# A change to a kernel

A Trainium2 kernel in raw Bass. Each change is traced through the code before it is run; then its result is given, and at the end why.

## The inputs

From the reference program:

~~~python
D_MODEL = 2048
BATCH = 1
SEQ = 256
DEPTH = 2
EPS = 1e-6
M_WIDTH = D_MODEL // 4
M_HEAD_DIM = 128
M_HEADS = M_WIDTH // M_HEAD_DIM
M_CHUNK = 128
M_CONV = 4
S_WIDTH = D_MODEL // 4
S_GROUP = 16
S_GROUPS = S_WIDTH // S_GROUP
S_STATE = 64
S_DT_MIN = 0.001
S_DT_MAX = 0.1
N_WIDTH = D_MODEL - M_WIDTH - S_WIDTH
N_HEAD_DIM = 128
N_HEADS = N_WIDTH // N_HEAD_DIM
N_KV_HEADS = N_HEADS // 4
CMP_BLOCK = 32
CMP_STRIDE = 16
CMP_HIDDEN = N_HEAD_DIM
SLC_BLOCK = 64
SLC_TOPK = 16
WINDOW = 512
Q_BLOCK = 128
ROPE_THETA = 10000.0
NEG_INF = -1e30
FORCED_SCORE = 1e9
D_FF = ((8 * D_MODEL // 3 + 127) // 128) * 128
FFN_CONV = 3
PROJ_SIZES = (2 * M_WIDTH, M_WIDTH, M_WIDTH, M_HEADS, M_HEADS, S_WIDTH, N_WIDTH, 6 * N_KV_HEADS * N_HEAD_DIM, 3 * N_HEADS)
D_PROJ = 4 * M_WIDTH + 2 * M_HEADS + S_WIDTH + N_WIDTH + 6 * N_KV_HEADS * N_HEAD_DIM + 3 * N_HEADS
kernel_name = "hybrid_mlstm_s5_nsa_trunk"
~~~

The reference program's inputs, by name, type and shape:

~~~text
x: float32 [1, 256, 2048]
c: float32 [1, 2048]
positions: int32 [1, 256]
w_ada: float32 [2, 2048, 12288]
b_ada: float32 [2, 12288]
g_pre_mix: float32 [2, 2048]
g_post_mix: float32 [2, 2048]
g_pre_ffn: float32 [2, 2048]
g_post_ffn: float32 [2, 2048]
w_in: float32 [2, 2048, 5152]
w_out: float32 [2, 2048, 2048]
m_conv_w: float32 [2, 4, 1024]
m_conv_b: float32 [2, 1024]
m_i_bias: float32 [2, 4]
m_f_bias: float32 [2, 4]
m_norm_g: float32 [2, 4, 128]
s_lam_re: float32 [2, 32, 64]
s_lam_im: float32 [2, 32, 64]
s_log_dt: float32 [2, 32]
s_b_re: float32 [2, 32, 64, 16]
s_b_im: float32 [2, 32, 64, 16]
s_c_re: float32 [2, 32, 16, 64]
s_c_im: float32 [2, 32, 16, 64]
s_d: float32 [2, 512]
s_w_glu: float32 [2, 512, 512]
s_b_glu: float32 [2, 512]
n_cmp_pos: float32 [2, 2, 32, 128]
n_cmp_w1: float32 [2, 2, 4096, 128]
n_cmp_w2: float32 [2, 2, 128, 128]
f_w_up: float32 [2, 2048, 11008]
f_conv_w: float32 [2, 3, 5504]
f_conv_b: float32 [2, 5504]
f_w_down: float32 [2, 5504, 2048]
~~~

## The kernel

This version passes the check below. Parts that the changes do not touch are left out, as marked.

~~~python
import numpy as np
import concourse.bass as bass
from concourse import mybir
from concourse.alu_op_type import AluOpType as ALU
from contextlib import ExitStack
F32 = mybir.dt.float32
F32R = mybir.dt.float32r
I32 = mybir.dt.int32
ACT = mybir.ActivationFunctionType
AX = mybir.AxisListType
P = 128
D, SEQ, DEPTH = 2048, 256, 2
EPS = 1e-6
KT = D // P
TT = SEQ // P
HD = 128
MH = 4
S_GROUPS, S_STATE, S_GROUP = 32, 64, 16
ST = S_GROUPS * S_STATE // P
UT = S_GROUPS * S_GROUP // P
SQ = ST // UT
SC = 2 * S_GROUP
NH, NKV = 8, 2
GQ = NH // NKV
CB, CS = 32, 16
NC = SEQ // CS - 1
DFF = ((8 * D // 3 + 127) // 128) * 128
FT = DFF // P
SCALE = float(HD) ** -0.5
NEG = -1e30
TWO_PI = 6.283185307179586
TURN = 1.0 / TWO_PI
MAGIC = 12582912.0
PI_1, PI_2 = 6.28125, 0.0019350051879882812
PI_3 = TWO_PI - PI_1 - PI_2
PI_IN = 3.1415925
TWO_PI_IN = 6.283185
CH = KT * P // 2
KH = KT // 2
RING = 5
SPLIT = 4
AHEAD = SPLIT
C_IN = 0
C_GATES = 80
C_CMP = 82
N_CMP = 8
C_OUT = C_CMP + N_CMP
C_UP = C_OUT + 2 * KT
C_DOWN = C_UP + 4 * FT
CHUNKS = C_DOWN + 2 * FT
NSPLIT = CHUNKS - N_CMP
BODY = 20
assert CHUNKS % RING == 0 and CHUNKS % SPLIT == 0 and BODY % RING == 0 and BODY % SPLIT == 0
CYCLES = CHUNKS // RING
G_I, G_F, G_N = 0, 32, 64
NXS = KT + FT
FREE = 5
T_O, T_U, T_Q, T_KV, T_QK, T_V = 0, 4, 8, 16, 28, 36
NPROJ = 40
T_KC, T_VC, T_KS, T_VS, T_KW, T_VW = (T_KV + 2 * j for j in range(6))
W_S5 = NPROJ
NMIX = 56
UC = 1024
UNITS = 6 * D // UC
UG = UC // P
UCH = KT
ASLOT = 4
A_OFF, _o = {}, 0
for _name, _w in (("g_pre_mix", KT), ("g_post_mix", KT), ("g_pre_ffn", KT), ("g_post_ffn", KT), ("m_conv_w", 32),
                  ("m_conv_b", 8), ("m_norm_g", 4), ("s_d", 4), ("s_b_glu", 4), ("lam_re", ST), ("lam_im", ST),
                  ("log_dt", ST), ("f_conv_w", 3 * FT), ("f_conv_b", FT), ("i_bias", 1), ("f_bias", 1),
                  ("cmp_pos", 2 * CB), ("s_b_re", UT * P), ("s_b_im", UT * P), ("s_c_re", ST * SC),
                  ("s_c_im", ST * SC), ("cmp_w2", 2 * P)):
    A_OFF[_name] = (_o, _w)
    _o += _w
A_W = _o
K_OFF, _o = {}, 0
for _name, _w in (("ident", P), ("ones", P), ("rot", P), ("mask", 2 * P), ("mask_t", P), ("cmp_mask", TT * NC),
                  ("cmp_valid", TT * NC), ("sel", MH * P), ("steps", SEQ), ("inv_freq", 1), ("half_pi", 1), ("eps", 1),
# ... lines 80 to 82 left out
K_W = _o
def trunk(nc, x, c_cols, pos, consts, aux_d, ada_d, ada_b, glu_d, stream, out):
    with ExitStack() as ctx:
        def sb(name, shape, dt=F32):
            return ctx.enter_context(nc.sbuf_tensor(name, shape, dt))
        xs = sb("xs", [P, TT, D])
        scratch = sb("scratch", [P, 2 * KT * SEQ])
        at = nc.sbuf_base - 2 * KT * SEQ * 4
        hT_hi = nc.alloc_sbuf_tensor_at("hT_hi", [P, KT, SEQ], F32R, offset=at, align_bytes=32)
        hT_lo = nc.alloc_sbuf_tensor_at("hT_lo", [P, KT, SEQ], F32R, offset=at + KT * SEQ * 4,
                                        align_bytes=32)
        mix = sb("mix", [P, NMIX, SEQ])
        ring = sb("ring", [P, RING, CH])
        w_hi = sb("w_hi", [P, SPLIT, CH], F32R)
        at_hi = nc.sbuf_base - SPLIT * CH * 4
# ... lines 98 to 100 left out
        x_lo = sb("x_lo", [P, 2, SEQ], F32R)
        ada_w = sb("ada_w", [P, ASLOT, UC])
        spare_hi = nc.alloc_sbuf_tensor_at("spare_hi", [P, SPLIT, CH], F32, offset=at_hi, align_bytes=32)
        spare_lo = nc.alloc_sbuf_tensor_at("spare_lo", [P, SPLIT, CH], F32, offset=at_lo, align_bytes=32)
        ada_acc = sb("ada_acc", [P, 2, UC])
        gt_row = scratch[:, 3 * D:4 * D]
        aux = sb("aux", [P, A_W])
# ... lines 108 to 113 left out
        gg = sb("gg", [P, KT])
        cs = sb("cs", [P, KT])
        craw = sb("craw", [P, KT])
        stat = sb("stat", [P, 8])
# ... lines 118 to 122 left out
        att_s = sb("att_s", [P, 2, 16])
        sg24 = sb("sg24", [3 * NH, SEQ])
        ps = ctx.enter_context(nc.psum_tensor("ps", [P, 8, 512], F32))
        def A(name, a=None, b=None, p=P):
            o, w = A_OFF[name]
            return aux[0:p, o + (a or 0):o + (w if b is None else b)]
        def K(name, a=None, b=None, p=P):
            o, w = K_OFF[name]
            return cst[0:p, o + (a or 0):o + (w if b is None else b)]
        ident, ones = K("ident"), K("ones")
        class Signal:
            def __init__(self, name, per_layer=None):
                self.sem = ctx.enter_context(nc.semaphore(name))
                self.per_layer = per_layer
                self.given = 0
            def by(self, ins, n=1):
                self.given += n
                ins.then_inc(self.sem, n)
                return ins
            def wait(self, eng, l, k):
                eng.wait_ge(self.sem, l * self.per_layer + k)
            def chain(self, eng, l, ins):
                self.by(ins)
                self.wait(eng, l, self.given)
        def sem(name):
            return ctx.enter_context(nc.semaphore(name))
        cst_in, x_in, c_in, pos_in = sem("cst_in"), sem("x_in"), sem("c_in"), sem("pos_in")
        aux_in = sem("aux_in")
        ring_full = [sem(f"ring_full{s}") for s in range(RING)]
        ada_full = [sem(f"ada_full{s}") for s in range(ASLOT)]
        glu_in = sem("glu_in")
        out_done = [sem(f"out_done{t}") for t in range(TT)]
        w_used = sem("w_used")
        hi_ready = sem("hi_ready")
        raw_free = sem("raw_free")
        xhi_ready, xlo_ready = sem("xhi_ready"), sem("xlo_ready")
        acc_zero, acc_bias = sem("acc_zero"), sem("acc_bias")
        ada_step = sem("ada_step")
        ada_red = sem("ada_red")
        mod_ready = sem("mod_ready")
        cs_ready, rope_dve, rope_act = sem("cs_ready"), sem("rope_dve"), sem("rope_act")
        rms_act = Signal("rms_act", 8)
        rstd = Signal("rstd", 8)
        dve = Signal("dve", DVE_STEPS)
        act = Signal("act", ACT_STEPS)
        x_ready = Signal("x_ready", 4)
        xn_ready = Signal("xn_ready", 4)
        h_tr = Signal("h_tr", 16)
        modA_ready = Signal("modA_ready", 2)
        h_hi = Signal("h_hi", 2 * KT)
        h_tmp = Signal("h_tmp", 2 * (8 - len(H_BY_ACT)))
        h_lo = Signal("h_lo", 16)
        gg_ready = Signal("gg_ready", 2)
        gt_mm = Signal("gt_mm", 2)
        gt_ready = Signal("gt_ready", 2)
        in_ev = sem("in_ev")
        gate_ev = Signal("gate_ev", 3)
        s5_pd, s5_pa = Signal("s5_pd", 5), Signal("s5_pa", 4)
        s5_ph = Signal("s5_ph", 2 * UT)
        s5_nf1, s5_nf = Signal("s5_nf1", 2 * UT), Signal("s5_nf", UT)
        s5_ai = Signal("s5_ai", 2 * UT)
        s5_tab = Signal("s5_tab", UT)
        s5_b = Signal("s5_b", ST // 2)
        s5_h = Signal("s5_h", ST // 2)
        s5_bv = Signal("s5_bv", ST // 2)
        s5_c = Signal("s5_c", ST // 2)
        s5_y = Signal("s5_y", UT)
        s5_g = Signal("s5_g", UT)
        glu_mm, glu_z, glu_y = Signal("glu_mm", 2), Signal("glu_z", 4), Signal("glu_y", 1)
        rp_mm, rp_ev, rp_t, rp_d = (Signal(n, 7) for n in ("rp_mm", "rp_ev", "rp_t", "rp_d"))
        vt_mm, vt_ev = Signal("vt_mm", 5), Signal("vt_ev", 5)
        blk_ready = Signal("blk_ready", 2)
        ch_g, cc_mm, cc_ev = Signal("ch_g", 2), Signal("cc_mm", 1), Signal("cc_ev", 2)
        ITEMS = [(g, qt, kind) for g in range(NKV) for qt in range(TT) for kind in range(3)]
        NI = len(ITEMS)
# ... lines 198 to 209 left out
        m_hsq = Signal("m_hsq", 2)
        ff_tap, ff_conv, ff_gelu, ff_mul = sem("ff_tap"), sem("ff_conv"), sem("ff_gelu"), sem("ff_mul")
        every = [v for v in list(locals().values()) if isinstance(v, Signal)]
        S5T = mix[:, W_S5:W_S5 + 16, :]
        s5_pt = S5T[:, 0:4, :]
        spare_t = scratch[:, D:2 * D].rearrange("p (a b) -> p a b", b=SEQ)
        s5_S = (S5T[:, 8:12, :], spare_t[:, 0:4, :])
        s5_C = (S5T[:, 12:16, :], spare_t[:, 4:8, :])
        def s5_phase(u):
            return s5_pt if u == 0 else spare_hi[:, u - 1, :].rearrange("p (a b) -> p a b", b=SEQ)
        def s5_hb(q, part):
            return spare_lo[:, q % 2, part * 2 * SEQ:(part + 1) * 2 * SEQ]
        SP5 = lambda i: s5p[:, i, :]
        xn = mix[:, 0:KT, :].rearrange("p a b -> p (a b)").rearrange("p (t d) -> p t d", t=TT)
        hflat = scratch[:, 0:2 * D]
        h_t = mix[:, KT:2 * KT, :]
        junk = h_t.rearrange("p a b -> p (a b)").rearrange("p (t d) -> p t d", t=TT)
        glu_w = spare_lo[:, 2:4, :].rearrange("p a b -> p (a b)")
        def mtile(t):
            return mix[:, t, :] if isinstance(t, int) else mix[:, bass.ds(t, 1), :].rearrange("p a b -> p (a b)")
        psf = ps[:, :, :].rearrange("p a b -> p (a b)")
        pr = hflat[:, 0:2048].rearrange("p (b h s) -> p b h s", b=2, h=GQ)
        pt = hflat[:, 2048:3072].rearrange("p (s n) -> p s n", s=2)
        vtok = S5T[:, 0:4, :].rearrange("p a b -> p (a b)").rearrange("p (a h s e) -> p a h s e", a=2, h=2, s=2)
        blk = scratch[:, 0:2 * CB * 2 * NC].rearrange(
            "p (v s h j) -> p v s h j", v=2, s=CB, h=2)
        hid = hflat[:, 3072:3072 + 60].rearrange("p (v n) -> p v n", v=2)
        kcT = hflat[:, 3136:3136 + 30]
        vct = hflat[0:NC, 3200:3200 + 256].rearrange("p (h e) -> p h e", h=2)
        def rp_buf(n):
            return spare_hi[:, 3, (n % 2) * 2 * SEQ:(n % 2 + 1) * 2 * SEQ].rearrange("p (a b) -> p a b", a=2)
        vm = S5T[:, 12:16, :].rearrange("p a b -> p (a b)").rearrange("p (c h e) -> p c h e", c=2, h=MH)
        def m_buf(i):
            return S5T[:, 2 * i:2 * i + 2, :].rearrange("p a b -> p (a b)")
        m_dt = [hflat[:, 512 * i:512 * i + 512] for i in range(2)]
        m_swb = [hflat[:, 1024 + 512 * i:1536 + 512 * i] for i in range(2)]
        m_kwb, m_C, m_n, m_qib = (hflat[:, 2048 + 512 * i:2560 + 512 * i] for i in range(4))
        def m_cv(i):
            return scratch[:, i * SEQ:(i + 1) * SEQ]
        m_tap = spare_hi[:, 0, :].rearrange("p (a b) -> p a b", b=SEQ)
        m_hb, m_tb = m_buf(0), m_buf(1)
        m_e1, m_e2 = m_buf(2), m_buf(3)
        block = ctx.enter_context(nc.Block())
        @block.sync
        def _(sp):
            sp.dma_start(cst[:, :], consts[:, :]).then_inc(cst_in, 16)
            sp.dma_start(xs[:, :, :], x.rearrange("b (t p) d -> p (b t) d", p=P)).then_inc(x_in, 16)
            sp.wait_ge(ada_step, 3 * UCH)
            for s in range(RING):
                sp.dma_start(ring[:, s, :], stream[s, :, :]).then_inc(ring_full[s], 16)
            with sp.Fori(1, DEPTH * CYCLES) as cyc:
                for s in range(RING):
                    at = sp.snap(cyc * RING + s)
                    sp.wait_ge(raw_free, cyc * RING + (s - RING + 1))
                    sp.dma_start(ring[:, s, :], stream[bass.ds(at, 1), :, :].rearrange("a p n -> p (a n)")
                                 ).then_inc(ring_full[s], 16)
            for t in range(TT):
                x_ready.wait(sp, DEPTH - 1, 3 + t)
                sp.dma_start(out[0, t * P:(t + 1) * P, :], xs[:, t, :]).then_inc(out_done[t], 16)
            for t in range(TT):
                sp.wait_ge(out_done[t], 16)
        @block.gpsimd
        def _(pool):
            def wait(sem_, value):
                value = value if isinstance(value, int) else pool.to_reg(value)
                pool.wait_ge(c_in, 16)
                pool.wait_ge(sem_, value)
            def unit(u, a, red):
                if not isinstance(u, int):
                    u = nc.s_assert_within(u, 0, DEPTH * UNITS - 1)
                if not isinstance(red, int) or red > 0:
                    wait(ada_red, red)
                pool.memset(ada_acc[:, a, :], 0.0).then_inc(acc_zero, 1)
                wait(acc_zero, u + 1)
                pool.dma_start(ada_acc[0:1, a, :], ada_b[bass.ds(u, 1), :]).then_inc(acc_bias, 16)
                for j in range(UCH):
                    s = j % ASLOT
                    if not isinstance(u, int) or UCH * u + j >= ASLOT:
                        wait(ada_step, UCH * u + (j - ASLOT + 1))
                    pool.dma_start(ada_w[:, s, :],
                                   ada_d[bass.ds(u * UCH + j, 1), :, :].rearrange("a p n -> p (a n)")).then_inc(ada_full[s], 16)
            pool.dma_start(craw[:, :], c_cols[:, :]).then_inc(c_in, 16)
            pool.dma_start(posi[:, :], pos[:, :]).then_inc(pos_in, 16)
            pool.dma_start(aux[:, :], aux_d[0, :, :]).then_inc(aux_in, 16)
            for u in range(4):
                unit(u, u % 2, u - 1)
            with pool.Fori(0, DEPTH) as l:
                with pool.Fori(0, 2) as i:
                    u = l * UNITS + i * 2
                    unit(u + 4, 0, u + 4)
                    unit(u + 5, 1, u + 4)
                def whole_turns(u):
                    for n, (b, first) in enumerate(((s5_S[u % 2], 1), (s5_C[u % 2], 2))):
                        wait(s5_ph.sem, l * s5_ph.per_layer + 2 * u + first)
                        s5_nf1.by(pool.tensor_scalar(b, b, -MAGIC, None, ALU.add, ALU.bypass))
                        wait(s5_nf1.sem, l * s5_nf1.per_layer + 2 * u + n + 1)
                        w = pool.tensor_tensor(b, b, s5_phase(u), ALU.subtract)
                    s5_nf.by(w)
                whole_turns(0)
                wait(w_used, l * CHUNKS + C_CMP)
                pool.dma_start(glu_w, glu_d[bass.ds(l, 1), :, :].rearrange("a p n -> p (a n)")).then_inc(glu_in, 16)
                rc = rope_c[:, :].unsqueeze(1).to_broadcast([P, 2, SEQ])
                rs = rope_s[:, :].unsqueeze(1).to_broadcast([P, 2, SEQ])
                def rope(n):
                    t = ROPE_TILES[n]
                    x2 = mix[:, t:t + 2, :]
                    wait(rp_ev.sem, l * 7 + n + 1)
                    pool.tensor_tensor(rp_buf(n), rp_buf(n), rs, ALU.mult)
                    rp_t.by(pool.tensor_tensor(x2, x2, rc, ALU.mult))
                    wait(rp_t.sem, l * 7 + n + 1)
                    rp_d.by(pool.tensor_tensor(x2, x2, rp_buf(n), ALU.add))
                def blocks(kv):
                    wait(rp_d.sem, l * 7 + 1)
                    for h in range(NKV):
                        x3 = mix[:, (T_KC, T_VC)[kv] + h, :].rearrange("p (n s) -> p s n", s=CS)
                        for hf in range(2):
                            o = A_OFF["cmp_pos"][0] + kv * CB + hf * CS
                            e = aux[:, o:o + CS].unsqueeze(2).to_broadcast([P, CS, NC])
                            b = pool.tensor_tensor(blk[:, kv, hf * CS:(hf + 1) * CS, h, :], x3[:, :, hf:hf + NC], e,
                                                   ALU.add)
                    blk_ready.by(b)
                rope(0)
# ... lines 332 to 339 left out
                for n in (4, 5, 6):
                    rope(n)
                wait(s5_h.sem, l * s5_h.per_layer + 6)
                cw, cb = A_OFF["m_conv_w"][0], A_OFF["m_conv_b"][0]
                keys = S5T[:, 8:12, :]
# ... lines 345 to 348 left out
                for j in (1, 2, 3):
                    wait(mc_p.sem, l * mc_p.per_layer + mc_p.given)
                    for i in range(4):
                        at_ = cw + 4 * (4 + i) + 3 - j
                        mc_p.by(pool.tensor_scalar(m_tap[:, i, j:SEQ], mix[:, T_QK + 4 + i, 0:SEQ - j],
                                                   aux[:, at_:at_ + 1], None, ALU.mult, ALU.bypass))
                    wait(mc_p.sem, l * mc_p.per_layer + mc_p.given)
                    mc_p.by(pool.tensor_tensor(keys[:, :, j:SEQ], keys[:, :, j:SEQ], m_tap[:, :, j:SEQ], ALU.add))
                for a in range(2):
                    unit(l * UNITS + (8 + a), a, l * UNITS + (7 + a))
                with pool.Fori(0, 2) as i:
                    unit(l * UNITS + 10 + i, 0, l * UNITS + 10 + i)
                with pool.If(l < DEPTH - 1):
                    with pool.Fori(2, 6) as i:
                        unit(l * UNITS + 10 + i, 0, l * UNITS + 10 + i)
                    nxt = nc.s_assert_within(l + 1, 1, DEPTH - 1)
                    wait(w_used, l * CHUNKS + C_DOWN + 1)
                    pool.dma_start(aux[:, :], aux_d[bass.ds(nxt, 1), :, :].rearrange("a p n -> p (a n)")
                                   ).then_inc(aux_in, 16)
        @block.tensor
        def _(pe):
            def full(c, cyc):
                pe.wait_ge(ring_full[c % RING], cyc * 16 + 16)
            def split_ready(n):
                pe.wait_ge(raw_free, n + 1)
            def reduce_unit(u, a, free, bank=7, col=0):
                if not isinstance(free, int) or free > 0:
                    pe.wait_ge(mod_ready, free)
                pe.wait_ge(ada_step, u * UCH + UCH)
                for k in range(UG):
                    m = pe.matmul(ps[:, bank, col + k:col + k + 1], ada_acc[:, a, k * P:(k + 1) * P], ones[:, 0:1], start=True, stop=True)
                m.then_inc(ada_red, 1)
            def norm_transposes(l, n):
                for t in range(TT):
                    xn_ready.wait(pe, l, 2 * n + t + 1)
                    for b in range(8):
                        for k in range(2):
                            m = pe.transpose(ps[:, b, k * SEQ + t * P:k * SEQ + (t + 1) * P],
                                             xn[:, t, (2 * b + k) * P:(2 * b + k + 1) * P], ident)
                        if t == TT - 1:
                            h_tr.by(m)
            def proj(n, c, bank, col=0, wait_ev=None, h_part=None):
                for half in range(2):
                    split_ready(n + half)
                    if wait_ev is not None and half == 0:
                        pe.wait_ge(*wait_ev)
                    if h_part is not None:
                        h_part(half)
                    s = (c + half) % SPLIT
                    for kk in range(KH):
                        k = half * KH + kk
                        ks = slice(kk * P, (kk + 1) * P)
                        for p, (w, h) in enumerate(((w_hi, hT_hi), (w_hi, hT_lo), (w_lo, hT_hi))):
                            m = pe.matmul(ps[:, bank, col:col + SEQ], w[:, s, ks], h[:, k, :],
                                          start=k == 0 and p == 0, stop=k == KT - 1 and p == 2)
                    m.then_inc(w_used, 1)
            def gate_rows(l, n):
                gg_ready.wait(pe, l, n + 1)
                for k in range(KT):
                    m = pe.matmul(ps[:, k // 4, (k % 4) * P:(k % 4 + 1) * P], gg[:, k:k + 1].to_broadcast([P, P]),
                                  ident, start=True, stop=True)
                gt_mm.by(m)
            def to_tokens(n, x0, c, k, last):
                xs_ = k % 2
                pe.wait_ge(xlo_ready, x0 + 1)
                for half in range(2):
                    split_ready(n + half)
                    s = (c + half) % SPLIT
                    for t in range(TT):
                        ts_ = slice(t * P, (t + 1) * P)
                        for p, (xx, w) in enumerate(((x_hi, w_hi), (x_hi, w_lo), (x_lo, w_hi))):
                            for b in range(2):
                                m = pe.matmul(ps[:, 4 * t + 2 * half + b, :], xx[:, xs_, ts_], w[:, s, b * 512:(b + 1) * 512],
                                              start=k == 0 and p == 0, stop=last and p == 2)
                    m.then_inc(w_used, 1)
            pe.wait_ge(cst_in, 16)
            for u in range(4):
                reduce_unit(u, u % 2, u)
            with pe.Fori(0, DEPTH) as l:
                norm_transposes(l, 0)
                with pe.Fori(0, 2) as i:
                    for s in range(BODY):
                        c = 2 * s
# ... lines 432 to 434 left out
                        if s in ADA_IN_PE:
                            a = ADA_IN_PE.index(s)
                            u = l * UNITS + i * 2 + (4 + a)
                            reduce_unit(u, a, u)
                proj(l * CHUNKS + C_GATES, C_GATES, 5)
# ... lines 440 to 443 left out
                def s5_in(q):
                    ut = q // 2
                    if q >= 1:
                        s5_bv.wait(pe, l, q)
                    for part, name in ((0, "s_b_re"), (1, "s_b_im")):
                        for half in range(2):
                            r = SC * (2 * (q % 2) + half)
                            o = A_OFF[name][0] + ut * P
                            m = pe.matmul(ps[:, 2 * part + half, 0:SEQ], aux[r:r + SC, o:o + P],
                                          mix[r:r + SC, T_U + ut, :], start=True, stop=True)
                    s5_b.by(m)
                def rotated(n):
                    if n >= 2:
                        rp_ev.wait(pe, l, n - 1)
                    t = ROPE_TILES[n]
                    rp_mm.by(pe.matmul(ps[:, 4 + n % 2, :], K("rot"), mix[:, t:t + 2, :], start=True, stop=True))
                def compress(i):
                    v, qr = i // 4, i % 4
                    if qr == 0:
                        blk_ready.wait(pe, l, v + 1)
                    c = C_CMP + i
                    full(c, l * CYCLES + c // RING)
                    for j in range(8):
                        pos_i = 8 * qr + j
                        m = pe.matmul(ps[:, 7, 64 * v:64 * v + 30], ring[:, c % RING, j * P:(j + 1) * P],
                                      blk[:, v, pos_i, :, :], start=pos_i == 0, stop=pos_i == CB - 1)
                    m.then_inc(w_used, 1)
# ... lines 471 to 474 left out
                for q in range(ST // 2):
# ... lines 476 to 480 left out
                    s5_h.wait(pe, l, q + 1)
                    if q % 2 == 0 and ut >= 1:
                        s5_y.wait(pe, l, ut)
                    for half in range(2):
# ... lines 485 to 621 left out
                for a in range(2):
                    reduce_unit(l * UNITS + (8 + a), a, l * UNITS + 8, 0, a * UG)
                pe.wait_ge(mod_ready, l * UNITS + 10)
                norm_transposes(l, 1)
                def up(i, k):
                    for col in range(2):
                        c = C_UP + 4 * k + 2 * col
                        proj(l * CHUNKS + i * BODY + c, c, k, col * SEQ,
                             (ff_mul, l * (FREE + FT) + i * 5 + (k + 1)) if col == 0 else None,
                             (lambda half: h_lo.wait(pe, l, 12 + 4 * half)) if k == col == 0 else None)
# ... lines 632 to 644 left out
                def down(i, k, peeled=False, last=False):
                    c = C_DOWN + 2 * k
                    to_tokens(l * CHUNKS + i * BODY + c, l * NXS + i * 10 + (KT + k), c, k if peeled else k + 2, last)
# ... lines 648 to 655 left out
        def _(s):
            s.wait_ge(c_in, 16)
            s.activation(cs[:, :], craw[:, :], ACT.Silu).then_inc(cs_ready, 1)
            for n, dst in enumerate((rope_s, rope_c)):
                s.wait_ge(rope_dve, ROPE_STEPS[n])
                s.activation(dst[:, :], mix[:, 2 + n, :], ACT.Sin).then_inc(rope_act, 1)
            s.wait_ge(x_in, 16)
            def apart(sem_, value):
                value = value if isinstance(value, int) else s.to_reg(value)
                s.wait_ge(c_in, 16)
                s.wait_ge(sem_, value)
            with s.Fori(0, DEPTH) as l:
                def w_head(c, i=0, used=True):
                    s.wait_ge(ring_full[c % RING], l * (CYCLES * 16) + i * (BODY // RING * 16) + (c // RING * 16 + 16))
                    if used:
                        s.wait_ge(w_used, l * CHUNKS + i * BODY + (c - SPLIT + 1))
                    s.activation(w_hi[:, c % SPLIT, :], ring[:, c % RING, :], ACT.Copy).then_inc(hi_ready, 1)
                def x_head(k, t, used=None):
                    src = mtile(t)
                    if used is not None:
                        apart(w_used, used)
                    s.activation(x_hi[:, k % 2, :], src, ACT.Copy).then_inc(xhi_ready, 1)
                def rms(n, src):
                    for t in range(TT):
                        if n == 2:
                            x_ready.wait(s, l, t + 1)
                        rms_act.by(s.activation(junk[:, t, :], src(t), ACT.Square, accum_out=stat[:, t:t + 1]))
                        rms_act.wait(s, l, 2 * n + t + 1)
                        rstd.by(s.activation(stat[:, 2 + t:3 + t], stat[:, t:t + 1], ACT.Sqrt, bias=K("eps"),
                                             scale=1.0 / D))
                def h_evac(n):
                    modA_ready.wait(s, l, n + 1)
                    for b in range(8):
                        h_tr.wait(s, l, 8 * n + b + 1)
                        for k in (2 * b, 2 * b + 1):
                            src = ps[:, b, k % 2 * SEQ:(k % 2 + 1) * SEQ]
                            if b in H_BY_ACT:
                                s.activation(h_t[:, k, :], src, ACT.Identity, bias=mod[:, 1, k:k + 1],
                                             scale=modA[:, k:k + 1])
                            h_hi.by(s.activation(hT_hi[:, k, :], src, ACT.Identity, bias=mod[:, 1, k:k + 1],
                                                 scale=modA[:, k:k + 1]))
                def gt_evac(n):
                    gt_mm.wait(s, l, n + 1)
                    gt_ready.by(s.activation(gt_row[:, :], psf[:, 0:D], ACT.Copy))
# ... lines 700 to 704 left out
                def in_tile(i, k, dst, head=True):
                    s.wait_ge(w_used, l * CHUNKS + i * (2 * BODY) + (2 * k + 2))
                    s.activation(dst, ps[:, k % 5, 0:SEQ], ACT.Copy).then_inc(in_ev, 1)
                    if head:
                        for c in (2 * k + AHEAD, 2 * k + AHEAD + 1):
                            w_head(c, i * 2)
                def phases(u):
                    ph, sn, co = s5_phase(u), s5_S[u % 2], s5_C[u % 2]
                    for j in range(SQ):
                        m = s.activation(ph[:, j, :], K("steps"), ACT.Copy, scale=s5p[:, 10, SQ * u + j:SQ * u + j + 1])
                    s5_ai.by(m)
                    s5_ai.wait(s, l, 2 * u + 1)
                    s5_ph.by(s.activation(sn, ph, ACT.Identity, bias=K("magic")))
                    s5_ai.by(s.activation(co, ph, ACT.Identity, bias=K("quarter")))
                    s5_ai.wait(s, l, 2 * u + 2)
                    s5_ph.by(s.activation(co, co, ACT.Identity, bias=K("magic")))
                for k in range(BODY):
                    in_tile(0, k, mix[:, k + T_U, :])
# ... lines 723 to 735 left out
                s.wait_ge(w_used, l * CHUNKS + C_CMP)
                gate_ev.by(s.activation(rows[:, 0, :], ps[G_I:G_I + MH, 5, 0:SEQ], ACT.Identity, bias=A("i_bias", p=4)))
                gate_ev.by(s.activation(rows[:, 1, :], ps[G_F:G_F + MH, 5, 0:SEQ], ACT.Identity, bias=A("f_bias", p=4)))
                gate_ev.by(s.activation(sg24[:, :], ps[G_N:G_N + 3 * NH, 5, 0:SEQ], ACT.Sigmoid))
                gt_evac(0)
                def tables(u):
                    s5_nf.wait(s, l, u + 1)
                    s.activation(s5_S[u % 2], s5_S[u % 2], ACT.Sin, scale=-TWO_PI_IN)
                    s5_tab.by(s.activation(s5_C[u % 2], s5_C[u % 2], ACT.Sin, scale=-TWO_PI_IN, bias=K("half_pi")))
                def rotated(n):
                    rp_mm.wait(s, l, n + 1)
                    if n >= 2:
                        rp_d.wait(s, l, n - 1)
                    rp_ev.by(s.activation(rp_buf(n), ps[:, 4 + n % 2, :].rearrange("p (a b) -> p a b", a=2), ACT.Copy))
# ... lines 750 to 754 left out
                act.chain(s, l, s.activation(rows[:, 2, :], rows[:, 2, :], ACT.Exp, scale=-1.0))
                mg_a.by(s.activation(rows[:, 2, :], rows[:, 2, :], ACT.Ln, bias=1.0))
                for u in range(UT):
                    if u + 1 < UT:
# ... lines 759 to 778 left out
                for n in range(4):
# ... lines 780 to 782 left out
                    glu_z.by(s.activation(S5T[:, 4 + n, :], ps[:, 4 + n // 2, (n % 2) * SEQ:(n % 2 + 1) * SEQ], ACT.Sigmoid,
                                          bias=aux[:, o + n:o + n + 1]))
                vt_mm.wait(s, l, 5)
                vt_ev.by(s.activation(gates_t[:, :, :], ps[:, 6, 0:64].rearrange("p (t n) -> p t n", t=2)[:, :, 0:24],
                                      ACT.Copy))
                mg_d.wait(s, l, 2)
                m_row.by(s.activation(rows[:, 0, :], rows[:, 5, :], ACT.Exp, scale=-1.0))
                m_row.by(s.activation(rows[:, 2, P:SEQ], rows[:, 4, P:SEQ], ACT.Exp, scale=-1.0, bias=rcol[:, 0:1]))
                mc_p.wait(s, l, 19)
                mc_a.by(s.activation(mix[:, T_QK + 4:T_QK + 8, :], S5T[:, 8:12, :], ACT.Silu))
# ... lines 793 to 801 left out
                def exps(n):
                    g, qt, kind = ITEMS[n]
                    nk = NC if kind == 0 else (qt + 1) * P
                    ns_m.wait(s, l, n + 1)
                    for h in range(GQ):
                        e = s.activation(pr[:, n % 2, h, 0:nk], pr[:, n % 2, h, 0:nk], ACT.Exp,
                                         bias=att_s[:, n % 2, h:h + 1], accum_out=att_s[:, n % 2, 4 + h:5 + h])
                    ns_e.by(e)
                exps(0)
# ... lines 811 to 826 left out
                for ck in range(2):
# ... lines 828 to 837 left out
                    m_ss.wait(s, l, ck + 1)
                    m_rs.by(s.activation(m_e2, ps[:, 2, :], ACT.Sqrt, bias=K("eps"), scale=1.0 / HD))
                m_out.wait(s, l, 2)
                glu_y.wait(s, l, 1)
# ... lines 842 to 850 left out
                rms(1, lambda t: psf[:, t * D:(t + 1) * D])
                rms(2, lambda t: xs[:, t, :])
                h_evac(1)
                wo, bo = A_OFF["f_conv_w"][0], A_OFF["f_conv_b"][0]
                def gelu(i, k):
                    t = mtile(i * 5 + k)
                    apart(ff_conv, (l * FT + i * 5 + k) * 2 + 2)
                    s.activation(t, t, ACT.Gelu_apprx_tanh).then_inc(ff_gelu, 1)
                def tap(i, k):
                    t = i * 5 + k
                    w = aux[:, bass.ds(t * 3 + (wo + 2), 1)]
                    b = aux[:, bass.ds(t + bo, 1)]
                    apart(w_used, l * CHUNKS + i * BODY + (C_UP + 4 * k + 4))
                    s.activation(mtile(t), ps[:, k, 0:SEQ], ACT.Identity, scale=w, bias=b).then_inc(ff_tap, 1)
                def up(i, k, first=False):
                    c = C_UP + 4 * k + AHEAD
                    w_head(c, i)
                    if not first:
                        gelu(i, k - 1)
                    for j in (1, 2, 3):
                        w_head(c + j, i)
                    tap(i, k)
                for k in range(5):
                    up(0, k, k == 0)
                with s.Fori(1, 8) as i:
                    for k in range(5):
                        up(i, k)
# ... lines 878 to 884 left out
                def down(i, k, head=True):
                    c = C_DOWN + 2 * k + AHEAD
                    if head:
                        w_head(c, i)
                        w_head(c + 1, i)
                        x_head(k, i * 10 + (k + 2), l * CHUNKS + i * BODY + (C_DOWN + 2 * k + 2))
                with s.Fori(0, 4) as i:
                    for k in range(10):
                        down(i, k)
                down(4, 0)
                s.wait_ge(w_used, (l + 1) * CHUNKS)
                rms(3, lambda t: psf[:, t * D:(t + 1) * D])
                x_ready.wait(s, l, 4)
        @block.vector
        def _(v):
            def tt(o, a, b, op):
                return v.tensor_tensor(o, a, b, op)
            def ts(o, a, s1, s2, op0, op1):
                return v.tensor_scalar(o, a, s1, s2, op0, op1)
            def stt(o, a, s, b, op0, op1):
                return v.scalar_tensor_tensor(o, a, s, b, op0, op1)
            def reduced_angle(step, src, k, r, shifted, scratch):
                step(ts(k, src, TURN, MAGIC, ALU.mult, ALU.add))
                step(ts(k, k, -MAGIC, None, ALU.add, ALU.bypass))
                step(stt(r, k, -PI_1, src, ALU.mult, ALU.add))
                step(stt(r, k, -PI_2, r, ALU.mult, ALU.add))
                step(stt(r, k, -PI_3, r, ALU.mult, ALU.add))
                step(ts(r, r, PI_IN, -PI_IN, ALU.min, ALU.max))
                step(ts(shifted, r, TWO_PI / 4, None, ALU.add, ALU.bypass))
                step(ts(scratch, shifted, PI_IN, -TWO_PI, ALU.is_gt, ALU.mult))
                step(tt(shifted, shifted, scratch, ALU.add))
                step(ts(shifted, shifted, PI_IN, -PI_IN, ALU.min, ALU.max))
            done = [0]
            def pro(ins):
                done[0] += 1
                ins.then_inc(rope_dve, 1)
                v.wait_ge(rope_dve, done[0])
            v.wait_ge(cst_in, 16)
            v.wait_ge(pos_in, 16)
            pro(v.tensor_copy(mix[:, 0, :], posi[:, :]))
            pro(ts(mix[:, 0, :], mix[:, 0, :], K("inv_freq"), None, ALU.mult, ALU.bypass))
            reduced_angle(pro, mix[:, 0, :], mix[:, 1, :], mix[:, 2, :], mix[:, 3, :], mix[:, 4, :])
            assert done[0] == ROPE_STEPS[1]
            v.wait_ge(cs_ready, 1)
            def ada_chunk(u, j, a=0):
                if j == 0:
                    v.wait_ge(acc_bias, u * 16 + 16)
                v.wait_ge(ada_full[j % ASLOT], u * (UCH // ASLOT * 16) + (16 * (j // ASLOT) + 16))
                if j:
                    v.wait_ge(ada_step, u * UCH + j)
                stt(ada_acc[:, a, :], ada_w[:, j % ASLOT, :], cs[:, j:j + 1], ada_acc[:, a, :], ALU.mult,
                    ALU.add).then_inc(ada_step, 1)
            def ada_finish(u, col):
                v.wait_ge(ada_red, u + 1)
                v.tensor_copy(col, ps[:, 7, 0:UG]).then_inc(mod_ready, 1)
            modf = mod[:, :, :].rearrange("p a b -> p (a b)")
            with v.Fori(0, 2) as i:
                for a in range(2):
                    for j in range(UCH):
                        ada_chunk(i * 2 + a, j, a)
                for a in range(2):
                    ada_finish(i * 2 + a, modf[:, bass.ds(i * (2 * UG) + (2 + a) * UG, UG)])
            v.wait_ge(x_in, 16)
            v.wait_ge(rope_act, 2)
            with v.Fori(0, DEPTH) as l:
                step = lambda ins: dve.chain(v, l, ins)
                def norm_in(n, gain):
                    v.wait_ge(mod_ready, l * UNITS + (4 if n == 0 else 10))
                    modA_ready.by(stt(modA[:, :], mod[:, 2, :], 1.0, A(gain), ALU.add, ALU.mult))
                    for t in range(TT):
                        rstd.wait(v, l, 4 * n + t + 1)
                        step(v.reciprocal(stat[:, 4 + t:5 + t], stat[:, 2 + t:3 + t]))
                        xn_ready.by(ts(xn[:, t, :], xs[:, t, :], stat[:, 4 + t:5 + t], None, ALU.mult, ALU.bypass))
                    modA_ready.wait(v, l, n + 1)
                    for b in range(8):
                        h_hi.wait(v, l, KT * n + 2 * b + 2)
                        if b not in H_BY_ACT:
                            for k in (2 * b, 2 * b + 1):
                                w = ts(h_t[:, k, :], ps[:, b, k % 2 * SEQ:(k % 2 + 1) * SEQ], modA[:, k:k + 1],
                                       mod[:, 1, k:k + 1], ALU.mult, ALU.add)
                            h_tmp.by(w)
                            h_tmp.wait(v, l, h_tmp.given)
                        h_lo.by(tt(hT_lo[:, 2 * b:2 * b + 2, :], h_t[:, 2 * b:2 * b + 2, :],
                                   hT_hi[:, 2 * b:2 * b + 2, :].bitcast(F32), ALU.subtract))
                def w_rest(c, i=0):
                    v.wait_ge(hi_ready, l * NSPLIT + i * BODY + (c + 1 - (N_CMP if c >= C_OUT else 0)))
                    tt(w_lo[:, c % SPLIT, :], ring[:, c % RING, :], w_hi[:, c % SPLIT, :].bitcast(F32),
                       ALU.subtract).then_inc(raw_free, 1)
                def x_rest(k, t, n):
                    v.wait_ge(xhi_ready, n + 1)
                    tt(x_lo[:, k % 2, :], mtile(t), x_hi[:, k % 2, :].bitcast(F32), ALU.subtract).then_inc(xlo_ready, 1)
                def residual(n):
                    gt_ready.wait(v, l, n + 1)
                    for t in range(TT):
                        rstd.wait(v, l, 4 * n + 2 + t + 1)
                        step(v.reciprocal(stat[:, 6 + t:7 + t], stat[:, 2 + t:3 + t]))
                        tmp = mix[:, 0:8, :].rearrange("p a b -> p (a b)")
                        step(stt(tmp, psf[:, t * D:(t + 1) * D], stat[:, 6 + t:7 + t], gt_row[:, :], ALU.mult, ALU.mult))
                        x_ready.by(tt(xs[:, t, :], xs[:, t, :], tmp, ALU.add))
                        x_ready.wait(v, l, 2 * n + t + 1)
                def gate_gain(n, gain):
                    gg_ready.by(tt(gg[:, :], mod[:, 0, :], A(gain), ALU.mult))
# ... lines 987 to 990 left out
                def s5_first():
                    s5_pa.wait(v, l, 1)
                    s5_pd.by(tt(SP5(1), A("lam_re"), SP5(0), ALU.mult))
                    step(tt(SP5(3), A("lam_im"), SP5(0), ALU.mult))
                    reduced_angle(step, SP5(3), SP5(4), SP5(5), SP5(6), SP5(9))
                    s5_pd.by(ts(SP5(10), SP5(5), TURN, None, ALU.mult, ALU.bypass))
                    s5_pd.by(tt(SP5(11), A("lam_re"), A("lam_re"), ALU.mult))
                    step(tt(SP5(12), A("lam_im"), A("lam_im"), ALU.mult))
                    step(tt(SP5(11), SP5(11), SP5(12), ALU.add))
                    dve.by(v.reciprocal(SP5(11), SP5(11)))
                def s5_second():
# ... lines 1002 to 1024 left out
                    s5_pd.by(tt(cr, b5[0], b5[1], ALU.subtract))
                    s5_pd.by(stt(ci, b5[2], -1.0, b5[3], ALU.mult, ALU.subtract))
                with v.Fori(0, 2) as i:
                    for k in range(BODY):
                        if k < BODY - 1:
                            for c in (2 * k + AHEAD, 2 * k + AHEAD + 1):
                                w_rest(c, i * 2)
                        else:
                            with v.If(i < 1):
                                for c in (2 * k + AHEAD, 2 * k + AHEAD + 1):
                                    w_rest(c, i * 2)
                        for j in range(2 * UCH * k // ADA_STEPS, 2 * UCH * (k + 1) // ADA_STEPS):
                            if j < 2 * UCH:
                                ada_chunk(l * UNITS + i * 2 + (4 + j // UCH), j % UCH, j // UCH)
                        if k in (3, 8):
                            with v.If(i < 1):
                                s5_first() if k == 3 else s5_second()
                        if k - 1 in ADA_IN_PE:
                            a = ADA_IN_PE.index(k - 1)
                            ada_finish(l * UNITS + i * 2 + (4 + a), modf[:, bass.ds((i * 2 + a) * UG, UG)])
                v.wait_ge(mod_ready, l * UNITS + 8)
                gate_gain(0, "g_post_mix")
                pv = S5T[:, 0:8, :].rearrange("p a b -> p (a b)").rearrange("p (i n) -> p i n", i=4)
                fl = lambda a: a.rearrange("p a b -> p (a b)")
                two = lambda a: a.rearrange("p (a b) -> p a b", a=2)
                def s5_out(u):
                    s5_c.wait(v, l, 2 * u + 2)
                    o = A_OFF["s_d"][0] + u
                    s5_y.by(stt(mix[:, T_U + u, :], mix[:, T_U + u, :], aux[:, o:o + 1], ps[:, 6, 0:SEQ],
                                ALU.mult, ALU.add))
                for q in range(ST // 2):
# ... lines 1056 to 1070 left out
                    step(tt(t1, t3, t2, ALU.subtract))
                    if hq == 0 and u:
                        s5_out(u - 1)
                    for half in range(2):
# ... lines 1075 to 1104 left out
                for ck in range(2):
                    cs_ = slice(ck * P, (ck + 1) * P)
                    step(v.tensor_tensor_scan(rows[:, 4, cs_], rows[:, 3, cs_], rows[:, 3, cs_],
                                              rcol[:, 0:1] if ck else 0.0, ALU.max, ALU.max))
                    step(tt(rows[:, 5, cs_], rows[:, 7, cs_], rows[:, 4, cs_], ALU.add))
                    if ck == 0:
# ... lines 1111 to 1113 left out
                for i in range(4):
# ... lines 1115 to 1118 left out
                    for j in (1, 2, 3):
                        (step if j < 3 else mc_d.by)(
                            stt(dst[:, j:SEQ], src[:, 0:SEQ - j], wj(3 - j), dst[:, j:SEQ], ALU.mult, ALU.add))
                glu_z.wait(v, l, 4)
                glu_y.by(tt(mix[:, T_U:T_U + 4, :], mix[:, T_U:T_U + 4, :], S5T[:, 4:8, :], ALU.mult))
                mc_a.wait(v, l, 2)
                def masked(n):
# ... lines 1126 to 1135 left out
                    else:
                        s3 = ps[:, b:b + 2, :].rearrange("p a (c s) -> p (a c) s", c=2)[:, :, 0:nk]
                        m3 = K("mask", (1 - qt) * P, 2 * P)
                    step(stt(p3, s3, SCALE, m3.unsqueeze(1).to_broadcast([P, GQ, nk]), ALU.mult, ALU.add))
                    ns_m.by(v.tensor_reduce(att_s[:, n % 2, 0:4], p3, AX.X, ALU.max, negate=True))
                def weighted(n):
                    g, qt, kind = ITEMS[n]
# ... lines 1143 to 1207 left out
                residual(0)
                v.wait_ge(ada_red, l * UNITS + 10)
                v.tensor_copy(modf[:, 4 * UG:6 * UG], ps[:, 0, 0:2 * UG]).then_inc(mod_ready, 2)
                norm_in(1, "g_pre_ffn")
                v.sem_inc(ff_mul, FREE)
                wo = A_OFF["f_conv_w"][0]
                def conv(i, k):
                    t = i * 5 + k
                    g = mtile(t)
                    w = aux[:, wo + 3 * t:wo + 3 * t + 3] if isinstance(t, int) else aux[:, bass.ds(t * 3 + wo, 3)]
                    a = ps[:, k, 0:SEQ]
                    v.wait_ge(ff_tap, l * FT + i * 5 + (k + 1))
                    for j in (1, 2):
                        if j == 2:
                            v.wait_ge(ff_conv, (l * FT + i * 5 + k) * 2 + 1)
                        stt(g[:, j:SEQ], a[:, 0:SEQ - j], w[:, 2 - j:3 - j], g[:, j:SEQ], ALU.mult,
                            ALU.add).then_inc(ff_conv, 1)
                def gated(i, k):
                    g = mtile(i * 5 + k)
                    v.wait_ge(ff_gelu, l * FT + i * 5 + (k + 1))
                    tt(g, g, ps[:, k % 5, SEQ:2 * SEQ], ALU.mult).then_inc(ff_mul, 1)
# ... lines 1229 to 1259 left out
                def down(i, k):
                    c = C_DOWN + 2 * k + AHEAD
                    w_rest(c, i)
                    w_rest(c + 1, i)
                    x_rest(k, i * 10 + (k + 2), l * NXS + i * 10 + (KT + k + 2))
# ... lines 1265 to 1271 left out
ROPE_TILES = [T_KC, T_KS, T_KW, T_Q, T_Q + 2, T_Q + 4, T_Q + 6]
ROPE_STEPS = (8, 12)
DVE_STEPS, ACT_STEPS = 165, 2
H_BY_ACT = (2, 5, 7)
ADA_STEPS, ADA_IN_PE = 18, (10, 18)
def _columns(a, n):
    return a.reshape(a.shape[0], n, P).transpose(0, 2, 1)
def _weights(i):
    out = np.empty((DEPTH, CHUNKS, P, CH), np.float32)
    def columns(w, c0, n):
        w = w[:, :, c0:c0 + n * P].reshape(DEPTH, 2, KH, P, n, P)
        return w.transpose(0, 4, 1, 3, 2, 5).reshape(DEPTH, 2 * n, P, CH)
    def rows(w, n):
        return w.reshape(DEPTH, n, P, 2, CH).transpose(0, 1, 3, 2, 4).reshape(DEPTH, 2 * n, P, CH)
    w_in = i["w_in"]
    at = 0
# ... lines 1288 to 1303 left out
    def put(name, a):
        o, w = A_OFF[name]
        out[:, :a.shape[1], o:o + w] = a.reshape(DEPTH, a.shape[1], w)
# ... lines 1307 to 1333 left out
    def put(name, a, rows=P):
        o, w = K_OFF[name]
        out[:rows, o:o + w] = np.asarray(a).reshape(rows, w)
# ... lines 1337 to 1357 left out
def kernel(**inputs):
# ... lines 1359 to 1375 left out
    args = [nc.dram_tensor(k, a.shape, mybir.dt.from_np(a.dtype), kind="ExternalInput").ap() for k, a in arrays.items()]
    args.append(nc.dram_tensor("out", (1, SEQ, D), F32, kind="ExternalOutput").ap())
# ... lines 1378 to 1381 left out
~~~

## The check

Each version is built for the chip and then run in the instruction-level simulator with its race detector on. The run must end, and the outputs must be finite and agree with the reference within bounds. A version can fail by a data race, a semaphore race, a deadlock, NaN or inf, wrong values, a read of memory that it has not written, or a refusal by the build. The simulator fills memory that was never written with NaN and refuses most reads of bytes that still belong to an earlier tile.

## Change 1, to the kernel above

~~~diff
--- before.py
+++ after.py
@@ -40,6 +40,7 @@
 RING = 5
 SPLIT = 4
 AHEAD = SPLIT
+HEAD_UNITS, HEAD_SLOTS = 4, 9
 C_IN = 0
 C_GATES = 80
 C_CMP = 82
@@ -156,6 +157,7 @@
         hi_ready = sem("hi_ready")
         raw_free = sem("raw_free")
         xhi_ready, xlo_ready = sem("xhi_ready"), sem("xlo_ready")
+        head_full = [sem(f"head_full{s}") for s in range(HEAD_SLOTS)]
         acc_zero, acc_bias = sem("acc_zero"), sem("acc_bias")
         ada_step = sem("ada_step")
         ada_red = sem("ada_red")
@@ -249,13 +251,21 @@
         m_tap = spare_hi[:, 0, :].rearrange("p (a b) -> p a b", b=SEQ)
         m_hb, m_tb = m_buf(0), m_buf(1)
         m_e1, m_e2 = m_buf(2), m_buf(3)
+        def head_slot(n):
+            n = n % HEAD_SLOTS
+            return ring[:, n, :] if n < RING else ada_w[:, n - RING, :]
         block = ctx.enter_context(nc.Block())
         @block.sync
         def _(sp):
             sp.dma_start(cst[:, :], consts[:, :]).then_inc(cst_in, 16)
-            sp.dma_start(xs[:, :, :], x.rearrange("b (t p) d -> p (b t) d", p=P)).then_inc(x_in, 16)
-            sp.wait_ge(ada_step, 3 * UCH)
+            for n in range(HEAD_UNITS * UCH):
+                if n >= HEAD_SLOTS:
+                    sp.wait_ge(ada_step, n - HEAD_SLOTS + 1)
+                sp.dma_start(head_slot(n), ada_d[n, :, :]).then_inc(head_full[n % HEAD_SLOTS], 16)
+                if n == 2 * HEAD_SLOTS:
+                    sp.dma_start(xs[:, :, :], x.rearrange("b (t p) d -> p (b t) d", p=P)).then_inc(x_in, 16)
             for s in range(RING):
+                sp.wait_ge(ada_step, max(n for n in range(HEAD_UNITS * UCH) if n % HEAD_SLOTS == s) + 1)
                 sp.dma_start(ring[:, s, :], stream[s, :, :]).then_inc(ring_full[s], 16)
             with sp.Fori(1, DEPTH * CYCLES) as cyc:
                 for s in range(RING):
@@ -274,7 +284,7 @@
                 value = value if isinstance(value, int) else pool.to_reg(value)
                 pool.wait_ge(c_in, 16)
                 pool.wait_ge(sem_, value)
-            def unit(u, a, red):
+            def bias(u, a, red):
                 if not isinstance(u, int):
                     u = nc.s_assert_within(u, 0, DEPTH * UNITS - 1)
                 if not isinstance(red, int) or red > 0:
@@ -282,6 +292,10 @@
                 pool.memset(ada_acc[:, a, :], 0.0).then_inc(acc_zero, 1)
                 wait(acc_zero, u + 1)
                 pool.dma_start(ada_acc[0:1, a, :], ada_b[bass.ds(u, 1), :]).then_inc(acc_bias, 16)
+            def unit(u, a, red):
+                bias(u, a, red)
+                if not isinstance(u, int):
+                    u = nc.s_assert_within(u, 0, DEPTH * UNITS - 1)
                 for j in range(UCH):
                     s = j % ASLOT
                     if not isinstance(u, int) or UCH * u + j >= ASLOT:
@@ -291,8 +305,8 @@
             pool.dma_start(craw[:, :], c_cols[:, :]).then_inc(c_in, 16)
             pool.dma_start(posi[:, :], pos[:, :]).then_inc(pos_in, 16)
             pool.dma_start(aux[:, :], aux_d[0, :, :]).then_inc(aux_in, 16)
-            for u in range(4):
-                unit(u, u % 2, u - 1)
+            for u in range(HEAD_UNITS):
+                bias(u, u % 2, u - 1)
             with pool.Fori(0, DEPTH) as l:
                 with pool.Fori(0, 2) as i:
                     u = l * UNITS + i * 2
@@ -929,7 +943,7 @@
             def ada_chunk(u, j, a=0):
                 if j == 0:
                     v.wait_ge(acc_bias, u * 16 + 16)
-                v.wait_ge(ada_full[j % ASLOT], u * (UCH // ASLOT * 16) + (16 * (j // ASLOT) + 16))
+                v.wait_ge(ada_full[j % ASLOT], (u - HEAD_UNITS) * (UCH // ASLOT * 16) + (16 * (j // ASLOT) + 16))
                 if j:
                     v.wait_ge(ada_step, u * UCH + j)
                 stt(ada_acc[:, a, :], ada_w[:, j % ASLOT, :], cs[:, j:j + 1], ada_acc[:, a, :], ALU.mult,
@@ -938,12 +952,22 @@
                 v.wait_ge(ada_red, u + 1)
                 v.tensor_copy(col, ps[:, 7, 0:UG]).then_inc(mod_ready, 1)
             modf = mod[:, :, :].rearrange("p a b -> p (a b)")
-            with v.Fori(0, 2) as i:
-                for a in range(2):
-                    for j in range(UCH):
-                        ada_chunk(i * 2 + a, j, a)
-                for a in range(2):
-                    ada_finish(i * 2 + a, modf[:, bass.ds(i * (2 * UG) + (2 + a) * UG, UG)])
+            def head_finish(u):
+                at = (2 + u) * UG
+                ada_finish(u, modf[:, at:at + UG])
+            for u in range(HEAD_UNITS):
+                for j in range(UCH):
+                    n = u * UCH + j
+                    if j == 0:
+                        v.wait_ge(acc_bias, u * 16 + 16)
+                    else:
+                        v.wait_ge(ada_step, n)
+                    v.wait_ge(head_full[n % HEAD_SLOTS], n // HEAD_SLOTS * 16 + 16)
+                    stt(ada_acc[:, u % 2, :], head_slot(n), cs[:, j:j + 1], ada_acc[:, u % 2, :], ALU.mult,
+                        ALU.add).then_inc(ada_step, 1)
+                    if u and j == UCH // 2:
+                        head_finish(u - 1)
+            head_finish(HEAD_UNITS - 1)
             v.wait_ge(x_in, 16)
             v.wait_ge(rope_act, 2)
             with v.Fori(0, DEPTH) as l:
~~~

### Trace

**Step 1. The hunks, in order.**
- Constants: `HEAD_UNITS, HEAD_SLOTS = 4, 9`.
- Nine new semaphores `head_full`.
- `head_slot(n)` maps slots 0..4 to `ring` and 5..8 to `ada_w`.
- Sync queue: 64 head chunks go into nine slots. `xs` is loaded after chunk 18. The single wait `ada_step >= 3 * UCH` becomes one wait per ring slot.
- Pool: `unit` is split into `bias` (memset of `ada_acc`, bias DMA, `acc_zero`, `acc_bias`) and the chunk loads. The four head units now call only `bias`.
- Vector: the `ada_full` target is rebased by 4 units.
- Vector: the head loop is unrolled over `head_slot`, and `head_finish` runs in the middle of the next unit.

**Step 2. Shapes and legality.** `CH = 16*128/2 = 1024` and `UC = 1024`, so `ring[:, n, :]`, `ada_w[:, n - RING, :]` and `ada_d[n, :, :]` are all [128, 1024] fp32. `UCH = 16`, so the head has 64 chunks. The new `stt` takes SBUF operands starting at partition 0, so the two tensor inputs share a quadrant. No SBUF is added. `head_slot` is defined before the block that uses it.

**Step 3. Can a head DMA overwrite a chunk still being read?** Chunk 9 goes to slot 0 after `sp.wait_ge(ada_step, 1)`, and chunk 0's `stt` gives that step. Chunk 30 (slot 3) waits for 22, and chunk 21's `stt` is the 22nd. Chunk 63 (slot 0) waits for 55, given by chunk 54. Each `stt` had waited on `head_full[n % HEAD_SLOTS]` at `n // 9 * 16 + 16`, so the previous DMA of that slot has landed before the next is issued. No two DMAs in flight share a `head_full` semaphore.

**Step 4. Handing the ring over to the stream.** The last chunks for slots 0..4 are 63, 55, 56, 57 and 58. The waits are 64, 56, 57, 58 and 59. The first of them, 64, already covers the whole head. `ring_full[s]` still counts one increment of 16 for cycle 0, so `w_head` and the later ring loads see unchanged values.

**Step 5. Handing `ada_w` over to Pool.** Slots 5..8 last hold chunks 59, 60, 61 and 62, freed at steps 60, 61, 62 and 63. Unit 4 waits at `UCH * u + (j - ASLOT + 1)`, which is 61, 62, 63 and 64 for j = 0..3. Each is at least one past what is needed. For j = 4 the wait is 65, unit 4's own first step.

**Step 6. The `ada_full` counts.** Pool no longer increments these for units 0..3. Unit 4 j = 0 waits for `(4-4)*64 + 16 = 16`, the first DMA on slot 0. Unit 5 j = 15 waits for `64 + 16*3 + 16 = 128`, the eighth on slot 3. In layer 1, unit 16 waits for `12*64 + 16 = 784`, after twelve units of 64. The rebasing agrees with the DMAs issued.

**Step 7. Does the head make progress?** PE's `reduce_unit(u, u % 2, u)` waits `mod_ready >= u` and `ada_step >= 16u+16`. Unit 0 reduces at step 16. Vector does unit 1 chunks 0..8, then `head_finish(0)` waits `ada_red >= 1`, which is available. That copy makes `mod_ready` 1, and PE reduces unit 1 at step 32. Pool's `bias(2)` waits `ada_red >= 1` and `bias(3)` waits `ada_red >= 2`, which needs only `mod_ready` 1 and step 32. Vector's unit 3 start waits for `acc_bias` 64, supplied by `bias(3)`. The final `head_finish(3)` needs `ada_red` 4 and PE needs `mod_ready` 3, given by `head_finish(2)` inside unit 3. There is no cycle. Bank 7 alternates between PE write and Vector copy under `ada_red` and `mod_ready`.

**Step 8. The `xs` load.** It is issued once `ada_step` reaches 10. Scalar produces `cs` and the rope tables before its own `x_in` wait, and Vector waits on `x_in` only after the head. No circular wait arises. The columns written are `(2 + u) * UG`: 16, 24, 32 and 40, width 8, as before.

**Step 9. What ordered one bias DMA against the next?** The bias DMAs all use one semaphore: `.then_inc(acc_bias, 16)`. In the old `unit(0)`, Pool went on to chunk loads with waits up to `ada_step >= 12`. Vector's first step came after `v.wait_ge(acc_bias, 16)`. So by the time `unit(1)` issued its bias DMA, that of unit 0 had fully landed. The split removes those waits from the head.

Pool now runs as follows:
- `bias(0, 0, -1)`: memset, `wait(acc_zero, 1)`, bias DMA 0 issued.
- `bias(1, 1, 0)`: `red > 0` is false, so there is no `ada_red` wait. It does the memset of half 1, `wait(acc_zero, 2)`, and issues bias DMA 1.

The waits between the two DMAs are on `c_in` and `acc_zero`. Neither is given by DMA 0's completion.

**Step 10. Does Pool's queue order close that?** Both DMAs are issued from the same queue. The Trainium skill's DMA page says a software-generated DMA has all 16 engines post +1 independently, and that two DMAs in flight sharing a semaphore let a wait pass before the earlier one has landed. It also says placing both on one queue does not order their completion. So `acc_bias` can reach 16 from, say, 12 increments of DMA 0 and 4 of DMA 1. Vector's `v.wait_ge(acc_bias, u * 16 + 16)` for u = 0 can then pass while `ada_acc[0:1, 0, :]` is still being written. The question stays open into a fault: different increments can meet the wait.

**Step 11. Later units.** `bias(2)` waits `ada_red >= 1`, which follows only Vector's wait for 16. DMA 1 may still be in flight, so the wait for 32 at u = 1 has the same weakness. `bias(3)` waits `ada_red >= 2`, after unit 1 had passed 32. With `bias(4)` waiting `ada_red >= 4`, all four head increments are in before it. From there `unit` again has chunk waits between bias DMAs, so the weakness is confined to the head.

**Step 12. Weighing.** The slot reuse, rebased counts, bank 7 and liveness all close. The fault is the shared `acc_bias`, met at Vector's first head chunk. It does not depend on a rare schedule for being unordered, since nothing orders DMA 1's increments after Vector's wait for 16. A data race on row 0 of `ada_acc` would be its consequence, and wrong values would need an unlucky interleaving. The forecast is a semaphore race report at `acc_bias`. The remaining chance of passing is that the detector treats same-queue DMA increments as ordered.

Verdict before the run: it fails with a semaphore race (chance of passing: 14 in 100).

### Result

The version failed with a semaphore race.

~~~text
SemaphoreRace: DVE (I-8465) waits for semaphore $132 acc_bias >= 16, which can be met by Pool (I-256) (incremented it to 16) and also by Pool (I-260) (incremented it to 32): on hardware the wait may pass after either.
~~~

## Trying a fix

Steps 9 and 10 found it: Pool (I-256) and Pool (I-260) are the bias DMAs of units 0 and 1, and DVE (I-8465) is the wait for 16. Pool must wait for each earlier head total before the next bias DMA, which also mends Step 11's wait for 32.

~~~diff
--- before.py
+++ after.py
@@ -307,4 +307,6 @@
             pool.dma_start(aux[:, :], aux_d[0, :, :]).then_inc(aux_in, 16)
             for u in range(HEAD_UNITS):
+                if u:
+                    wait(acc_bias, 16 * u)
                 bias(u, u % 2, u - 1)
             with pool.Fori(0, DEPTH) as l:
~~~

Pool waits for `acc_bias` 16, 32 and 48 before bias DMAs 1, 2 and 3, so their increments follow those that Vector's waits count. DMA 4 follows `ada_red >= 4`, hence Vector's wait for 64. No total changes, and each awaited DMA is already issued, so no cycle appears. The remaining risk is a second fault hidden by the first, in the new slot hand-over or in left-out lines that relied on the slower head. Chance of passing: 88 in 100.

The patched version passed the check.

The run confirms that the three waits remove the race and that the slot hand-over holds in the simulator; the patched version was not run on a chip. The patch cures the fault. It gives up the overlap of neighbouring head bias DMAs, and holds back each `memset` too, which could precede the wait. "Pool must wait" is too strong: one semaphore per bias DMA in flight would also do.

## Why change 1 failed

The deciding rule is from the Trainium skill's DMA page: the 16 engines of a software-generated DMA each post their +1 independently, so two DMAs in flight on one semaphore can pass a wait before the first has landed. In the passing kernel, unit 0's chunk loads waited up to `ada_step >= 12`, which follows Vector's first wait on `acc_bias`. By that page a chip could accumulate into row 0 of `ada_acc` while the bias is still arriving, giving wrong values. No chip run shows it here.

The trace in hindsight. The forecast of a semaphore race was right, and Steps 9 and 10 decided it. The later counts hold too: the handover waits are 61 to 64, and the layer 1 target is 12 * 64 + 16 = 784. The message settles the doubt of Step 12: being issued from one queue does not order the increments of two DMAs for the checker. Step 11's weakness at the later head waits fits the code, but the message names only the wait for 16, and the patched version closes all of them together, so no run tested them alone. No deciding step rested on left-out lines.

To carry over. When loads are moved off a queue and only a small DMA per unit stays, list the waits that went with the loads, and check for each wait on a semaphore that the remaining DMAs share that every increment it does not count is ordered after the wait itself or after the increments it counts. DMAs in flight together may share a semaphore whose only waits are for their full total.
